# A change to a kernel

A Trainium2 kernel in raw Bass. Each change is traced through the code before it is run; then its result is given, and at the end why.

## The inputs

From the reference program:

~~~python
D_MODEL = 1024
BATCH = 1
SEQ = 1024
DEPTH = 2
DEC_BATCH = 8
DEC_SEQ = 4
PAST_LEN = 2048
PAGE_SIZE = 128
HEAD_DIM = 64
A_HEADS = 4
A_KV_HEADS = 2
IDX_HEADS = 4
IDX_DIM = 64
TOPK_MAX = 256
Q_BLOCK = 128
B_HEADS = 4
B_DK = 64
B_DV = 64
C_HEADS = 4
C_PATTERNS = ((128, 1), (512, 4), (2048, 16))
C_MAX_WINDOW = 2048
D_HEADS = 4
RET_DECAY_BASE = 5.0
ROPE_BASE = 10000.0
LIN_CHUNK = 64
N_BUCKETS = 32
MAX_DISTANCE = 2048
D_FF = -(-8 * D_MODEL // (3 * 256)) * 256
EPS = 1e-6
NEG_BIG = -1e30
F_FLOOR = 1e-30
D_IN = sum(w for _, w in IN_SPLITS)
MIX_WIDTH = (A_HEADS + C_HEADS + D_HEADS) * HEAD_DIM + B_HEADS * B_DV
kernel_name = 'hymba_style_dsa_hgrn2_dilated_retention_step'
F32 = jnp.float32
_drawn_inputs = setup_inputs
def setup_inputs(seed: int = 0) -> dict:
    key = jax.random.key(seed)
    ks = jax.random.split(key, 20)
    n_pages = PAST_LEN // PAGE_SIZE
    n_used = DEC_BATCH * n_pages
    n_pool = n_used + (n_used + 3) // 4
    c_buf = min(C_MAX_WINDOW, PAST_LEN)
    nrm = lambda k, shape, s: s * jax.random.normal(k, shape, F32)
    page_table = jax.random.permutation(ks[7], n_pool)[:n_used].reshape(DEC_BATCH, n_pages).astype(jnp.int32)
    return {
        'x_prompt': nrm(ks[0], (BATCH, SEQ, D_MODEL), 1.0),
        'x_sample': nrm(ks[1], (DEC_BATCH, DEC_SEQ, D_MODEL), 1.0),
        'cache_a_kv': nrm(ks[2], (DEPTH, n_pool, PAGE_SIZE, 2, A_KV_HEADS, HEAD_DIM), 1.0),
        'cache_a_kidx': nrm(ks[3], (DEPTH, n_pool, PAGE_SIZE, IDX_DIM), 1.0),
        'cache_c_kv': nrm(ks[4], (DEPTH, DEC_BATCH, c_buf, 2, C_HEADS, HEAD_DIM), 1.0),
        'state_hgrn': nrm(ks[5], (DEPTH, DEC_BATCH, B_HEADS, B_DK, B_DV), 1.0),
        'state_ret': nrm(ks[6], (DEPTH, DEC_BATCH, D_HEADS, HEAD_DIM, HEAD_DIM), 1.0),
        'page_table': page_table,
        'norm_mix': 1.0 + nrm(ks[8], (DEPTH, D_MODEL), 0.05),
        'w_in': nrm(ks[9], (DEPTH, D_MODEL, D_IN), D_MODEL ** -0.5),
        'hgrn_lb_logits': nrm(ks[10], (DEPTH, B_HEADS * B_DK), 1.0),
        'hgrn_norm': 1.0 + nrm(ks[11], (DEPTH, B_DV), 0.05),
        'rel_bias': nrm(ks[12], (N_BUCKETS, A_HEADS + C_HEADS), 0.1),
        'w_out': nrm(ks[13], (DEPTH, MIX_WIDTH, D_MODEL), MIX_WIDTH ** -0.5),
        'norm_ffn': 1.0 + nrm(ks[14], (DEPTH, D_MODEL), 0.05),
        'w_gate': nrm(ks[15], (DEPTH, D_MODEL, D_FF), D_MODEL ** -0.5),
        'w_up': nrm(ks[16], (DEPTH, D_MODEL, D_FF), D_MODEL ** -0.5),
        'w_down': nrm(ks[17], (DEPTH, D_FF, D_MODEL), D_FF ** -0.5),
        'norm_final': 1.0 + nrm(ks[18], (D_MODEL,), 0.05),
    }
def setup_inputs(seed=0):
    import zlib
    import numpy as np
    out = dict(_drawn_inputs(seed))
    spreads = {}
    factors = {'rel_bias': 4.374}
    for name, (base, spread) in spreads.items():
        noise = np.random.default_rng([zlib.crc32(name.encode()), seed]).standard_normal(out[name].shape)
        drawn = base * np.exp(spread * noise) if base else spread * noise
        out[name] = jnp.asarray(drawn.astype(out[name].dtype))
    for name, factor in factors.items():
        out[name] = (out[name] * factor).astype(out[name].dtype)
    return out
~~~

## The kernel

This version passes the check below. Parts that the changes do not touch are left out, as marked.

~~~python
from contextlib import ExitStack
import math
import numpy as np
import concourse.bass as bass
from concourse import mybir
F32 = mybir.dt.float32
F32R = mybir.dt.float32r
BF16 = mybir.dt.bfloat16
U32 = mybir.dt.uint32
I32 = mybir.dt.int32
ALU = mybir.AluOpType
ACT = mybir.ActivationFunctionType
AX = mybir.AxisListType.X
P = 128
D = 1024
DEPTH = 2
SEQ = 1024
NB, NT = 8, 4
NS = NB * NT
TT = SEQ + NS
KR = D // P
NCH, CW = 3, TT // 3
TILES = SEQ // P
PAST, PAGE, NPAGE, POOL = 2048, 128, 16, 160
E = 64
# ... lines 26 to 36 left out
NSLOT = 4
J_A, J_B, J_CV, J_C, J_D, J_OUT, J_GU = 0, 7, 15, 17, 21, 29, 37
PART = 6
# ... lines 40 to 46 left out
C_ONES, C_BD = _take(P), _take(P)
# ... lines 48 to 51 left out
C_EBD = _take(2 * 16)
# ... lines 53 to 61 left out
XO, MIX, AQ, AV, BI, CR, CV, SC, SS, QZA, WORK = (
    0, 8448, 16896, 20064, 21252, 23556, 27780, 30084, 35332, 34308, 37412)
SQ, ACC, VAR = (33664, 8448), (35776, 10560), (33664, 11616)
# ... lines 65 to 76 left out
QF, KG, TB, ATT_B, ATT_D = AQ, AQ + 2 * TT, WKEY, 12672, AQ
ZB, ZI = AQ, MIX + 6 * TT
XPART = [0, 3, 5, 7, KR]
TW = [0, 528, 264, 128, 64, 32, 16, 8]
KT = SC
ST, SIN, VB, KTS, ATS = KT + 2048, KT + 3072, KT + 4096, KT + 6144, KT + 6400
DILB, QZC, OSC = SC + 2816, [SC + 1280, SC + 1984], [AQ + 4 * CK, AQ + 4 * CK + 256]
# ... lines 84 to 89 left out
STAGE = [10496, 34308, 34308 + 9 * P]
STAGED = [0, 0, 1, 2, 1, 2, 1, 2]
# ... lines 92 to 99 left out
def build(nc, xT, wjobs, gains, consts, bits_u, ropet, decays, onehot, linemask, relb, lblog, ptab,
# ... lines 101 to 103 left out
    with ctx:
        def sb(name, shape, dt=F32, stack=ctx):
            return stack.enter_context(nc.sbuf_tensor(name, shape, dt))
        with ExitStack() as once:
            Hn = sb("Hn", [P, KR, TT], F32, once)
            WS = sb("WS", [P, NSLOT, SLOT], F32, once)
            U = sb("U", [P, WORK], F32, once)
        HnR = sb("HnR", [P, KR, TT], F32R)
        WSR = sb("WSR", [P, NSLOT, SLOT], F32R)
        sb("U_0", [P, HNH])
        HNHR = sb("HNHR", [P, KR, TT], F32R)
        HDHR = sb("HDHR", [P, PART * TT], F32R)
        HDLR = sb("HDLR", [P, PART * TT], F32R)
        WHR = sb("WHR", [P, NSLOT, 1024], F32R)
        sb("U_1", [P, WORK - SIL])
        X = U[:, XO:XO + KR * TT].rearrange("p (r t) -> p r t", t=TT)
# ... lines 120 to 129 left out
        PS = ctx.enter_context(nc.psum_tensor("PS", [P, 8, 512], F32))
        PSF = PS[:, :, :].rearrange("p b n -> p (b n)")
# ... lines 132 to 145 left out
        iq_in = {n: ctx.enter_context(nc.semaphore(f"iq_in{n}")) for n in range(4, NB)}
# ... lines 147 to 159 left out
        w_in = [ctx.enter_context(nc.semaphore(f"w_in{i}")) for i in range(NSLOT)]
        layer_sems = []
        def sem(name):
            s = ctx.enter_context(nc.semaphore(name))
            layer_sems.append(s)
            return s
        nrm_sq, nrm_acc, nrm_sum, nrm_inv, nrm_done = map(
            sem, ("nrm_sq", "nrm_acc", "nrm_sum", "nrm_inv", "nrm_done"))
        pj_ps, pj_ev = sem("pj_ps"), sem("pj_ev")
        pd_ps, pd_ev, pd_in, pd_rot, pd_val, pd_gate = (
            sem(f"pd_{q}") for q in ("ps", "ev", "in", "rot", "val", "gate"))
        pd_st = [sem(f"pd_st{i}") for i in range(3)]
        out_dma, x_out, x_in = sem("out_dma"), sem("x_out"), sem("x_in")
        sc_ps, sc_relu, sc_acc = sem("sc_ps"), sem("sc_relu"), sem("sc_acc")
        iqz0, iqz = sem("iqz0"), sem("iqz")
        ik_in = [sem(f"ik_in{i}") for i in range(4)]
        ss_ps, ss_relu, ss_wsel, ss_sum, ss_done = map(sem, ("ss_ps", "ss_relu", "ss_wsel", "ss_sum", "ss_done"))
        bi_in = [sem("bi_in0"), sem("bi_in1")]
        at_qk, at_add, at_exp, at_rc, at_tr, at_pt, at_pv, at_rb, at_mix = map(
            sem, ("at_qk", "at_add", "at_exp", "at_rc", "at_tr", "at_pt", "at_pv", "at_rb", "at_mix"))
        qz0, qz = sem("qz0"), sem("qz")
        kp_in = [sem("kp_in0"), sem("kp_in1"), sem("kp_in2")]
        vp_in = [sem("vp_in0"), sem("vp_in1"), sem("vp_in2")]
        cb_in = [sem(f"cb_in{i}") for i in range(4)]
# ... lines 184 to 189 stand in the diff
        g_qf, g_z, g_att, g_msk, g_msa, g_sat = map(
            sem, ("g_qf", "g_z", "g_att", "g_msk", "g_msa", "g_sat"))
        g_ready, g_tr, g_kn, g_kv, g_s, g_in, g_vb = map(
            sem, ("g_ready", "g_tr", "g_kn", "g_kv", "g_s", "g_in", "g_vb"))
        g_sin, g_skv, g_sst, g_o, g_sq, g_mean, g_cen, g_inv, g_gate, g_mix = map(
            sem, ("g_sin", "g_skv", "g_sst", "g_o", "g_sq", "g_mean", "g_cen", "g_inv", "g_gate", "g_mix"))
        gu_ps, gu_silu, gu_h = sem("gu_ps"), sem("gu_silu"), sem("gu_h")
        w_split, dn_ps, dn_add = sem("w_split"), sem("dn_ps"), sem("dn_add")
        sbias_in = sem("sbias_in")
        def cst(c, n):
            return CT[:, c:c + n]
        ident = cst(C_ID, P)
        def rows(base, n):
            return U[:, base:base + n * TT].rearrange("p (r t) -> p r t", t=TT)
        aq, iq, br, cr = rows(AQ, 3), rows(IQ, 3), rows(BR, 6), rows(CR, 4)
# ... lines 205 to 207 left out
        dr, zd, gate_d = Hn[:, 0:4, :], Hn[:, 4:8, :], Hn[:, 4:6, :]
        ndv = U[:, NDV:NDV + 2048].rearrange("p (i c) -> p i c", c=256)
        vown = (nbi[0:NS, 8, :], U[0:NS, DOWN:DOWN + 256])
        mixall = rows(MIX, KR)
        mixa, mixb, mixc, mixd = (mixall[:, 2 * m:2 * m + 2, :] for m in range(4))
# ... lines 213 to 228 left out
        LB, OML, EPSC = sm[:, 83:85], sm[:, 85:87], sm[:, 90:91]
# ... lines 230 to 233 left out
        NRM = ((nrm_sq, nrm_acc, nrm_sum, nrm_inv, 0), (nrm_sq, nrm_acc, nrm_sum, nrm_inv, 1),
               (first_sq, first_acc, first_sum, first_inv, 0))
        NRM_AT = (0, 1, 1)
        GFIN = GN[:, 2 * KR * DEPTH:2 * KR * DEPTH + KR]
        def slot(j, n):
# ... lines 239 to 247 stand in the diff
        proj = []
        for r in range(3):
            proj.append((J_A + r, "T", iq[:, r, :], 128))
# ... lines 251 to 284 left out
        UNITS = [(0, i) for i in range(TILES)] + [(1, i) for i in reversed(range(TILES))]
        GROUPS = [(u, hh, g) for u, (_, i) in enumerate(UNITS) for hh in range(2) for g in range((i + 4) // 4)]
        NU, NG = len(UNITS), len(GROUPS)
# ... lines 288 to 298 left out
        def att_units(k):
            at = (ATT_B, ATT_D)[k]
# ... lines 301 to 305 left out
        blk = [f0]
# ... lines 307 to 316 left out
        def pages(eng, L, pool_ap, dst, done, n, part=0):
# ... lines 318 to 320 left out
            for p in range(NPAGE):
                o = dst + p * PAGE
                eng.dma_start(U[part:part + pool_ap.shape[1], o:o + PAGE],
                              pool_ap[bass.ds(places[p] + L * POOL, 1)].rearrange("a p n -> (a p) n")
                              ).then_inc(done, 16)
        @block.gpsimd
        def _(pool):
# ... lines 328 to 331 left out
            with pool.Fori(0, DEPTH) as L:
                def load(j, n, used):
                    pool.wait_ge(*slot_used(used))
                    pool.dma_start(slot(j % NJOBS, n), wjobs[bass.ds(L * NJOBS + j, 1), :, 0:n].rearrange(
                        "a p n -> (a p) n")).then_inc(w_in[j % NJOBS % NSLOT], 16)
# ... lines 337 to 343 left out
                    pages(pool, L, v_pool, KB[n % 3], vq_in[n], n)
                def index_keys(n):
                    if n == 7:
# ... lines 347 to 353 stand in the diff
                    elif j == J_D + 4:
                        keys(3)
                        keys(5)
                    elif j == J_D + 5:
                        keys(7)
                    elif j == J_D + 6:
                        values(0)
                    elif j == J_D + 7:
                        values(3)
                        values(5)
                    elif j == J_OUT:
                        values(7)
                    load(j, job_floats(j), j - NSLOT)
                for i in range(NSLOT):
                    load(NJOBS + i, job_floats(i), max(j for j in range(NJOBS) if j % NSLOT == i))
# ... lines 369 to 375 left out
        def _(sp):
            sp.dma_start(PT[:, :], ptab).then_inc(ptab_in, 16)
            for i in range(4):
                part = slice(XPART[i], XPART[i + 1])
                sp.dma_start(X[:, part, :], xT[:, part, :]).then_inc(x_ld[i], 16)
            sp.wait_ge(ptab_in, 16)
            with sp.Fori(0, DEPTH) as L:
# ... lines 383 to 386 left out
                def store(dst, src):
                    sp.dma_start(dst, src).then_inc(out_dma, 16)
                    outs[0] += 1
                def bias_tiles(k, p):
                    for hh, h in enumerate(PAIRS[k][p]):
                        o = BIAS[k][p] + hh * SEQ
                        sp.dma_start(U[:, o:o + SEQ], btile[4 * k + h]).then_inc(bi_in[p], 16)
# ... lines 394 to 433 left out
                bias_tiles(0, 1)
                def cached(pool_ap, n, dst):
                    sp.dma_start(dst, pool_ap[bass.ds(L * NB + n, 1)].rearrange("a p n -> (a p) n")).then_inc(cb_in[n % 4], 16)
# ... lines 437 to 443 left out
                sp.wait_ge(as_k, NB + 4)
                for n in range(4, NB):
                    cached(ckT, n, held(n))
                sp.wait_ge(at_mix, NU)
                sp.dma_start(U[:, SIN:SIN + 1024], lay(sh)).then_inc(st_in, 16)
# ... lines 449 to 458 stand in the diff
                sp.dma_start(U[:, SIN_T:SIN_T + TT], ropet[:, TT:2 * TT]).then_inc(tab_in, 16)
# ... lines 460 to 466 stand in the diff
                for n in range(4, NB):
                    cached(cv, n, U[:, VC[n - 4]:VC[n - 4] + 2 * CK])
                sp.wait_ge(out_dma, 144)
                sp.wait_ge(at_mix, 2 * NU)
                sp.dma_start(U[:, SIN:SIN + 1024], lay(sr)).then_inc(st_in, 16)
                sp.dma_start(U[0:NS, DOWN:DOWN + 256].rearrange("p (r c) -> p r c", r=2), dval[0:NS, :, 8 * P:9 * P]
                             ).then_inc(pd_val, 16)
                sp.wait_ge(as_v, 2 * NB)
                sp.wait_ge(g_ready, 2)
                for r in range(2):
                    sp.dma_start(ndv[:, :, r * P:(r + 1) * P],
                                 dval[:, r, 0:8 * P].rearrange("p (i c) -> p i c", c=P)).then_inc(pd_val, 16)
                sp.wait_ge(as_mix, 2)
                sp.dma_start(X[:, 0:4, :], xres[:, 0:4, :]).then_inc(x_in, 16)
                sp.wait_ge(g_sat, 2)
                sp.dma_start(gate_d, dtok[:, 4:6, :]).then_inc(pd_gate, 16)
                sp.wait_ge(g_mix, 1)
                sp.dma_start(X[:, 4:8, :], xres[:, 4:8, :]).then_inc(x_in, 16)
                sp.wait_ge(g_sst, 2)
# ... lines 486 to 493 left out
            sp.dma_start(yT, Hn[:, :, :]).then_inc(out_dma, 16)
            sp.wait_ge(out_dma, 16)
        @block.tensor
        def _(pe):
# ... lines 498 to 503 left out
            def norm_sums(which):
                _, acc, done, _, base = NRM[which]
# ... lines 506 to 782 left out
            def gla(k, steps):
# ... lines 784 to 805 left out
                def products(r):
                    for c in range(TILES):
                        for a in range(2):
                            h = a + 2 * r
                            m = mm(PS[a * 64:a * 64 + 64, 5 - r, c * 64:(c + 1) * 64],
                                   klt[:, r, c, a * 64:a * 64 + 64], nbd[:, c, h * 64:(h + 1) * 64],
                                   start=True, stop=True, skip_group_check=True)
                    m.then_inc(g_kv, 1)
# ... lines 814 to 856 left out
                if k == 0:
                    pe.wait_ge(g_z, 14)
                pe.wait_ge(g_kn, 3 * k + 1)
# ... lines 860 to 864 left out
                pe.wait_ge(g_kn, 3 * k + 2)
# ... lines 866 to 868 left out
                m.then_inc(g_tr, 1)
# ... lines 870 to 876 left out
                for n in range(NB):
                    for h in range(H):
                        a, r = (h % 2) * 64, h // 2
                        so = SIN + n * P + r * 64
                        m = mm(PS[a:a + 64, 6, r * NS + n * NT:r * NS + (n + 1) * NT], U[a:a + 64, so:so + 64],
                               qe[a:a + 64, r, SEQ + n * NT:SEQ + (n + 1) * NT], start=False, stop=True,
                               skip_group_check=True)
                m.then_inc(g_sin, 1)
                pe.wait_ge(g_s, k + 1)
                for c in range(1, TILES):
# ... lines 887 to 890 left out
                m.then_inc(g_in, 1)
                pe.wait_ge(g_kn, 3 * k + 3)
                pe.wait_ge(g_vb, k + 1)
                for h in range(H):
                    a, r = (h % 2) * 64, h // 2
# ... lines 896 to 914 stand in the diff
                        pe.wait_ge(nrm_done, ready + k // 4 + 1)
                    mm(out, w(k)[0], x(k)[0], start=k == 0, stop=False)
                for k in range(n):
# ... lines 918 to 920 left out
                return i
            def halves(j):
                hi = WHR[:, j % NSLOT, :]
# ... lines 924 to 946 stand in the diff
                    for c in range(NCH):
                        t = 3 * r + c
                        if r == 0:
                            pe.wait_ge(dn_add, f * (3 * KR) + (3 * KR - 3 if c == 0 else 3 * KR))
                        pe.wait_ge(gu_h, f * (3 * PART) + t + 1)
                        def x(k):
                            return HNHR[:, k, c * CW:(c + 1) * CW], HnR[:, k, c * CW:(c + 1) * CW]
                        for b, j in enumerate((jg, ju)):
                            if c == 0:
                                pe.wait_ge(w_split, f * PJ + 2 * r + b + 1)
                            i = split_products(PS[:, 2 * (t % 3) + b, 0:CW], halves(j), x, KR,
                                               2 * NCH + 2 * c if r == 0 and b == 0 else None)
# ... lines 959 to 972 left out
            with pe.Fori(0, DEPTH) as L:
# ... lines 974 to 986 left out
                sample_a(L)
                pe.wait_ge(as_mix, 1)
                attend(0, qa, ka, lambda h, j: na[:, j, (h // 2) * 64:(h // 2) * 64 + 64])
# ... lines 990 to 996 stand in the diff
                def kc(h, o, w):
                    a = (h % 2) * 64
                    return cr[a:a + 64, 2 + h // 2, o:o + w]
                attend(1, qc, kc, lambda h, j: ncv[:, j, h * 64:(h + 1) * 64])
# ... lines 1001 to 1008 stand in the diff
                    ffn_part(f, PART)
                ffn_part(NPART, LASTR)
# ... lines 1011 to 1015 left out
        def _(act):
            def copy(out, in_):
                return act.activation(out, in_, ACT.Copy)
            def table(f, n):
                act.activation(sm[:, 152 + n:153 + n], EPSC, f)
# ... lines 1021 to 1025 left out
            def norm_squares(which, ready):
                sq, acc, _, _, base = NRM[which]
                at, tot = SQ[NRM_AT[which]], ACC[NRM_AT[which]]
                for m in range(KR):
                    if m < KR - 1:
# ... lines 1031 to 1034 left out
                        act.activation(U[:, o:o + TT], X[:, m, :], ACT.Square).then_inc(sq, 1)
                        continue
                    act.wait_ge(acc, 9 * base + m - 2)
                    for c in range(NCH):
                        ready(3 * m + c + 1)
                        o = at + (m % 2) * TT + c * CW
                        act.activation(U[:, o:o + CW], X[:, m, c * CW:(c + 1) * CW], ACT.Square).then_inc(sq, 1)
            def norm_inverse(which):
                _, _, done, inv, base = NRM[which]
                o = VAR[NRM_AT[which]]
                table(ACT.Ln, which)
                for c in range(NCH):
                    act.wait_ge(done, NCH * base + c + 1)
                    act.activation(U[:, o + c * CW:o + (c + 1) * CW], PS[:, (6 + c) % 8, 0:CW], ACT.Ln, bias=EPSC,
                                   scale=1.0 / D)
# ... lines 1050 to 1072 left out
            def project(nos):
                for n in nos:
# ... lines 1075 to 1077 left out
                    scale = E ** -0.5 if j in (J_A + 4, J_A + 5, J_C, J_C + 1) else 1.0
# ... lines 1079 to 1122 left out
            def spread_q(k):
                act.wait_ge(qz0, k + 1)
                for h in range(H):
                    if k == 0:
                        a, at, src = (h // 2) * 64, QZA, aq[:, h % 2, :]
                    else:
                        a, at, src = (h % 2) * 64, QZC[h // 2], cr[:, h // 2, :]
# ... lines 1130 to 1153 left out
            def retain(i, chunks=range(NCH)):
                at = STAGE[STAGED[i]]
# ... lines 1156 to 1174 left out
            def sample_a():
# ... lines 1176 to 1197 left out
                copy(U[:, SP:SP + 256], PS[:, 1, 0:256]).then_inc(as_os, 1)
# ... lines 1199 to 1204 left out
                i.then_inc(as_mix, 1)
                retain(7, (1, 2))
            def c_exp():
                act.wait_ge(as_max, 2)
                act.activation(HLOG, HLOG, ACT.Exp, bias=SMX, scale=-E ** -0.5, accum_out=SRS).then_inc(as_exp, 1)
            def c_turn():
                act.wait_ge(as_tr, 6)
                copy(U[:, CPT[0]:CPT[0] + 512], PS[:, 4, :]).then_inc(as_pt, 1)
# ... lines 1213 to 1215 left out
                copy(U[0:NS, CPT[7]:CPT[7] + P], PS[0:NS, 5, 384:512]).then_inc(as_pt, 1)
            def c_out(half):
                act.wait_ge(as_v, NB + 4 * half + 4)
                copy(U[:, OSC[half]:OSC[half] + 256], PS[:, (7, 4)[half], 0:256]).then_inc(as_os, 1)
            def c_mix():
                act.wait_ge(as_ot, 2)
                for h in range(H):
                    r, a = h // 2, (h % 2) * 64
                    o = r * P + NT * h
                    i = copy(tokens(mixc[:, r, :])[a:a + 64], pairs(PS[a:a + 64, 5, o:o + 1], 272))
                i.then_inc(as_mix, 1)
            def evict_b():
                att = att_units(0)
                for s in range(NB_DVE, len(STEPS_B)):
                    l, r, _ = STEPS_B[s]
                    w, n = 1 << (l - 1), 1 << (7 - l)
                    act.wait_ge(g_att, s + 1)
                    if s < NB_DVE + 2:
                        act.wait_ge(g_msk, s - 1)
                    prod = PSF[:, 1024 * (s % 3):1024 * (s % 3 + 1)].rearrange("p (g n w) -> p g n w", n=n, w=w)
                    dst = att[:, r].rearrange("p a c t -> p (a c) t")
                    for b in range(n):
# ... lines 1238 to 1259 stand in the diff
                act.activation(rows(ZB, 2), mixb, ACT.Square).then_inc(g_sq, 1)
                act.activation(br[:, 4:6, :], br[:, 4:6, :], ACT.Silu).then_inc(g_gate, 1)
                c_out(0)
                act.activation(sm[:, 159:160], EPSC, ACT.Exp)
                act.wait_ge(g_mean, 1)
                for c, b in enumerate((1, 3, 6)):
                    copy(z1[:, 0, c * CW:(c + 1) * CW], PS[:, b, 0:CW])
                copy(z1[:, 1, 0:2 * CW].rearrange("p (c w) -> p c w", w=CW), PS[:, 4:6, 0:CW])
                copy(z1[:, 1, 2 * CW:TT], PS[:, 7, 0:CW])
            def inverse_b():
                z1 = rows(ZI, 2)
                act.activation(z1, z1, ACT.Ln, bias=EPSC)
                act.drain()
# ... lines 1273 to 1289 stand in the diff
                    act.activation(U[:, SIL + (t % 3) * CW:SIL + (t % 3 + 1) * CW], PS[:, 2 * (t % 3), 0:CW],
                                   ACT.Silu).then_inc(gu_silu, 1)
            with act.Fori(0, DEPTH) as L:
# ... lines 1293 to 1303 left out
                act.activation(br[:, 0:2, :], br[:, 0:2, :], ACT.Silu).then_inc(g_act, 1)
# ... lines 1305 to 1307 left out
                act.wait_ge(pd_st[1], 64)
                attend(0)
                act.drain()
# ... lines 1311 to 1327 stand in the diff
                norm_squares(0, lambda n: act.wait_ge(wo_add, n))
                norm_inverse(0)
                table(ACT.Silu, 5)
                with act.Fori(0, NPART) as f:
                    gates(f, PART)
# ... lines 1333 to 1340 left out
        def _(v):
            tt, ts, stt = v.tensor_tensor, v.tensor_scalar, v.scalar_tensor_tensor
            def gather(which, m):
                sq, acc, _, _, base = NRM[which]
                at, tot = SQ[NRM_AT[which]], ACC[NRM_AT[which]]
                if m < KR - 1:
                    v.wait_ge(sq, 10 * base + m + 1)
                    o = at + (m % 2) * TT
                    tt(out=U[:, tot:tot + TT], in0=U[:, tot:tot + TT], in1=U[:, o:o + TT], op=ALU.add).then_inc(acc, 1)
                    return
                v.drain()
                for c in range(NCH):
# ... lines 1353 to 1355 left out
                    tt(out=t, in0=t, in1=U[:, o:o + CW], op=ALU.add).then_inc(acc, 1)
# ... lines 1357 to 1361 left out
            tt(out=lbd, in0=LBL[:, :, :], in1=bc(lbm, 2, DEPTH), op=ALU.subtract).then_inc(lb_step, 1)
# ... lines 1363 to 1365 left out
            for q in range(5):
                v.wait_ge(line_ps, q + 1)
                tt(out=U[0:8, LSUM + q * 436:LSUM + (q + 1) * 436], in0=PS[0:8, 1 + q, 0:436],
                   in1=U[0:8, INIT + LINE + q * 436:INIT + LINE + (q + 1) * 436], op=ALU.add).then_inc(line_sb, 1)
# ... lines 1370 to 1389 left out
            def halve(hi, lo, x):
                v.tensor_copy(hi, x)
                v.drain()
                return tt(out=lo, in0=x, in1=hi.bitcast(F32), op=ALU.subtract)
# ... lines 1394 to 1557 left out
            def sample_a():
# ... lines 1559 to 1561 left out
                ts(SMX, SMX, -E ** -0.5, None, ALU.mult).then_inc(as_max, 1)
                v.wait_ge(as_exp, 1)
                norm_rows()
            def norm_rows():
                v.reciprocal(SRC, SRS)
                v.drain()
                ts(DG(0), ident, SRC, None, ALU.mult).then_inc(as_dg, 1)
            def c_max():
# ... lines 1570 to 1573 left out
                ts(SMX, SMX, E ** -0.5, None, ALU.mult).then_inc(as_max, 1)
            def split_out(L, m):
                j = J_OUT + m
                loaded(v, L, j)
                if m >= NSLOT:
                    v.wait_ge(wo_ps, 3 * (m - NSLOT + 1))
                halve(out_hi(m), WSR[:, j % NSLOT, 0:1024], slot(j, 1024)).then_inc(wo_split, 1)
            def split_mix(k):
                halve(mix_hi(k), HNHR[:, k, :], mixall[:, k, :]).then_inc(mx_split, 1)
            def add_out(L):
                v.wait_ge(x_in, 32)
                for m in range(KR):
                    if 2 <= m < 6:
                        split_out(L, m + 2)
                    for c in range(NCH):
# ... lines 1589 to 1595 stand in the diff
                    if m == KR - 2:
                        v.wait_ge(out_dma, 176)
# ... lines 1598 to 1617 stand in the diff
                        prod = PS[:, 5 - r, c * 64:(c + 1) * 64]
                        if c == 0:
                            i = v.tensor_copy(sts[:, c, r, :], prod)
                        else:
                            i = stt(out=sts[:, c, r, :], in0=sts[:, c - 1, r, :], scalar=ebp[r][c], in1=prod,
                                    op0=ALU.mult, op1=ALU.add)
# ... lines 1624 to 1639 stand in the diff
                    ts(f0[:, r, :], f0[:, r, :], OML[:, r:r + 1], LB[:, r:r + 1], ALU.mult, ALU.add)
                v.drain()
                ts(f0, f0, F_FLOOR, None, ALU.max)
            def gla_b():
# ... lines 1644 to 1648 left out
                def diagonal(s, r, half):
                    v.wait_ge(g_att, s + 1)
                    tt(out=att[:, r, :, 4 * half:4 * half + 4, :],
                       in0=PSF[:, 1024 * (s % 3):1024 * (s % 3 + 1)].rearrange("p (a c t) -> p a c t", a=2, c=4),
                       in1=bc(bc(cst(C_ID, P), 1, 4), 1, 2), op=ALU.mult).then_inc(g_msk, 1)
# ... lines 1654 to 1660 left out
                def update(l, r):
                    w, n = 1 << (l - 1), TT if l < 3 else SEQ
                    qs, ks = (x[:, r, 0:n].rearrange("p (n s w) -> p n s w", s=2, w=w) for x in (qf, kg))
                    b = blk[l - 1][:, r, 0:n // w]
                    tt(out=qs[:, :, 1, :], in0=qs[:, :, 1, :], in1=bc(b[:, 0::2], 2, w), op=ALU.mult)
                    tt(out=ks[:, :, 0, :], in0=ks[:, :, 0, :], in1=bc(b[:, 1::2], 2, w), op=ALU.mult
                       ).then_inc(g_z, 1)
# ... lines 1668 to 1704 left out
            def gate_b():
                v.wait_ge(g_sq, 1)
                v.wait_ge(g_gate, 1)
                stt(out=mixb, in0=mixb, scalar=HG, in1=br[:, 4:6, :], op0=ALU.mult, op1=ALU.mult).then_inc(g_gated, 1)
            def finish_b():
                v.wait_ge(g_inv, 1)
                tt(out=mixb, in0=mixb, in1=rows(ZI, 2), op=ALU.mult).then_inc(g_mix, 1)
                v.drain()
# ... lines 1713 to 1723 left out
            def decay_d():
                v.drain()
                for dst, zr, c0, c1 in ((kld, 2, C_KD, C_KDS), (qed, 0, C_QD, C_QDS)):
                    for r in range(2):
                        for lo, w, n, c in ((0, P, TILES, c0), (SEQ, NT, NB, c1)):
                            i = tt(out=dst[:, r, lo:lo + n * w].rearrange("p (c w) -> p c w", w=w),
                                   in0=zd[:, zr + r, lo:lo + n * w].rearrange("p (c w) -> p c w", w=w),
                                   in1=bc(CT[:, c + r * w:c + (r + 1) * w], 1, n), op=ALU.mult)
                    i.then_inc(g_dec, 1)
            def gla_d():
# ... lines 1734 to 1736 left out
                for s, (_, r, half) in enumerate(STEPS_D):
                    v.wait_ge(g_att, len(STEPS_B) + s + 1)
                    tt(out=att[:, r, :, 4 * half:4 * half + 4, :],
                       in0=PSF[:, 1024 * (s % 3):1024 * (s % 3 + 1)].rearrange("p (a c t) -> p a c t", a=2, c=4),
                       in1=bc(dec[:, r], 2, 4), op=ALU.mult).then_inc(g_msk, 1)
                for a in range(2):
                    i = tt(out=ats[:, a::2, :], in0=PS[0:NS, 6 + a, 0:2 * NS].rearrange("p (r t) -> p r t", r=2),
                           in1=U[0:NS, DEC + H * P:DEC + DECAYS].rearrange("p (h t) -> p h t", h=H)[:, a::2, :],
                           op=ALU.mult)
# ... lines 1746 to 1769 stand in the diff
                halve(WHR[:, j % NSLOT, 0:n], WSR[:, j % NSLOT, 0:n], slot(j, n)
                      ).then_inc(w_split, 1)
            def ffn_part(L, f, n):
                for r in range(n):
# ... lines 1774 to 1776 left out
                    for c in range(NCH):
                        t = 3 * r + c
                        v.wait_ge(gu_silu, f * (3 * PART) + t + 1)
                        hi = HDHR[:, t * CW:(t + 1) * CW]
                        lo = HDLR[:, t * CW:(t + 1) * CW]
                        x = U[:, HT + (t % 3) * CW:HT + (t % 3 + 1) * CW]
                        tt(out=x, in0=PS[:, 2 * (t % 3) + 1, 0:CW], in1=U[:, SIL + (t % 3) * CW:SIL + (t % 3 + 1) * CW],
                           op=ALU.mult)
                        v.drain()
                        halve(hi, lo, x).then_inc(gu_h, 1)
                for i in (2, 3):
                    split_weights(L, f, 2 * n + i, n * P)
                for m in range(KR):
                    for c in range(NCH):
                        v.wait_ge(dn_ps, f * (3 * KR) + 3 * m + c + 1)
                        xx = X[:, m, c * CW:(c + 1) * CW]
                        tt(out=xx, in0=PS[:, 3 * (m % 2) + c, 0:CW], in1=xx, op=ALU.add).then_inc(dn_add, 1)
# ... lines 1794 to 1803 left out
            with v.Fori(0, DEPTH) as L:
# ... lines 1805 to 1813 left out
                ts(OML, LB, -1.0, 1.0, ALU.mult, ALU.add)
                score()
                select()
# ... lines 1817 to 1833 stand in the diff
                v.drain().then_inc(dn_add, 3 * KR)
                norm_apply(0, GFFN, True, lambda c: (nrm_inv, c + 1))
                for i in (2, 3):
# ... lines 1837 to 1851 left out
def _constants():
# ... lines 1853 to 1864 left out
    ts, tt = tok[:, None], tok[None]
# ... lines 1866 to 1883 left out
    rows = 8 * ((ht // NT == head[None]) & (ht % NT == p[None] % NT))
# ... lines 1885 to 1921 left out
def _layout(inp):
# ... lines 1923 to 1926 left out
    for j0, cols in _columns().items():
        for q, c in enumerate(cols):
            part = w_in[:, :, :, c].transpose(0, 2, 1, 3)
# ... lines 1930 to 1956 left out
    st = lambda a: a.reshape(DEPTH, NB, 2, P, E).transpose(0, 3, 1, 2, 4).reshape(DEPTH, P, 1024)
# ... lines 1958 to 1989 left out
    sp = lambda a: a.reshape(DEPTH, 2, E, 2, E).transpose(0, 3, 1, 2, 4).reshape(DEPTH, 1, H, E, E)
# ... lines 1991 to 1995 left out
~~~

## The check

Each version is built for the chip and then run in the instruction-level simulator with its race detector on. The run must end, and the outputs must be finite and agree with the reference within bounds. A version can fail by a data race, a semaphore race, a deadlock, NaN or inf, wrong values, a read of memory that it has not written, or a refusal by the build. The simulator fills memory that was never written with NaN and refuses most reads of bytes that still belong to an earlier tile.

## Change 1, to the kernel above

~~~diff
--- before.py
+++ after.py
@@ -184,6 +184,7 @@
         as_l1 = sem("as_l1")
         as_k, as_qk, as_max, as_exp, as_dg, as_tr, as_pt, as_v, as_os, as_ot, as_mix = map(
             sem, ("as_k", "as_qk", "as_max", "as_exp", "as_dg", "as_tr", "as_pt", "as_v", "as_os", "as_ot", "as_mix"))
+        mp_split = sem("mp_split")
         wo_ps, wo_add, wo_split, mx_split = map(sem, ("wo_ps", "wo_add", "wo_split", "mx_split"))
         tab_in, dec_in, st_in = sem("tab_in"), sem("dec_in"), sem("st_in")
         g_act, g_dec, g_gated = sem("g_act"), sem("g_dec"), sem("g_gated")
@@ -239,9 +240,18 @@
             return WS[:, j % NSLOT, 0:n]
         def out_hi(m):
             s = m % NSLOT
-            return HDHR[:, 4 * TT + s * 1024:4 * TT + (s + 1) * 1024] if s < 2 else HDLR[:, (s - 2) * 1024:(s - 1) * 1024]
+            if s < 2:
+                return HnR[:, 6:8, :].rearrange("p r t -> p (r t)")[:, s * 1024:(s + 1) * 1024]
+            return HDHR[:, 4 * TT + (s - 2) * 1024:4 * TT + (s - 1) * 1024]
         def mix_hi(k):
-            return HDLR[:, 2048 + k * TT:2048 + (k + 1) * TT] if k < 4 else HDHR[:, (k - 4) * TT:(k - 3) * TT]
+            return HDLR[:, 2048 + k * TT:2048 + (k + 1) * TT] if k < 4 else \
+                HDLR[:, 2048 - TT:2048] if k == 4 else HDHR[:, (k - 5) * TT:(k - 4) * TT]
+        MEAN_AT, VAR_AT = ((6, 7), (0, 2), (1, 3)), ((4, 5), (6, 7), (0, 2))
+        UNIT_AT = (1, 3, 4, 5, 6, 7, 0, 2)
+        def pair(at):
+            return PS[:, at[0]:at[1] + 1:at[1] - at[0], 0:CW]
+        def part(c):
+            return slice(c * CW, (c + 1) * CW)
         SLOT_SUM = [16 * ((NJOBS - 1 - i) // NSLOT + 1) for i in range(NSLOT)]
         def loaded(eng, L, j, more=0):
             eng.wait_ge(w_in[j % NSLOT], L * SLOT_SUM[j % NSLOT] + 16 * (j // NSLOT + 1) + more * 16)
@@ -347,7 +357,17 @@
                         pool.wait_ge(nrm_done, 6)
                         pool.wait_ge(x_out, 16)
                     pages(pool, L, ikT, IKB[n % NIK], iq_in[n], n, 64)
+                def split_mix(k):
+                    hi = mix_hi(k)
+                    pool.tensor_copy(hi, mixall[:, k, :])
+                    pool.drain()
+                    pool.tensor_tensor(out=HNHR[:, k, :], in0=mixall[:, k, :], in1=hi.bitcast(F32), op=ALU.subtract
+                                       ).then_inc(mp_split, 1)
                 for j in range(NSLOT, NJOBS):
+                    if j == J_OUT + NSLOT:
+                        pool.wait_ge(at_mix, 2 * NU)
+                        for k in range(2):
+                            split_mix(k)
                     if j == NSLOT:
                         for n in range(4, NB):
                             index_keys(n)
@@ -449,10 +469,14 @@
                 sp.wait_ge(as_k, 2 * NB)
                 for n in range(4):
                     cached(cv, n, held(n))
+                sp.wait_ge(g_att, 4)
+                sp.wait_ge(g_qf, 1)
+                bias_tiles(1, 0)
+                sp.wait_ge(g_z, 2)
+                bias_tiles(1, 1)
                 sp.wait_ge(g_sst, 1)
                 store(lay(hgP), U[:, ST + 7 * P:ST + 8 * P])
                 store(lay(hgS), U[:, SIN:SIN + 1024])
-                bias_tiles(1, 0)
                 sp.wait_ge(as_v, NB + 4)
                 sp.dma_start(dr, dtok[:, 0:4, :]).then_inc(pd_in, 16)
                 sp.dma_start(U[:, COS:COS + TT], ropet[:, 0:TT]).then_inc(tab_in, 16)
@@ -460,7 +484,6 @@
                 for o in range(0, P, 64):
                     for a, z in ((0, 32), (32, 0)):
                         sp.dma_start(zd[o + z:o + z + 32], dtok[o + a:o + a + 32, 0:4, :]).then_inc(pd_rot, 16)
-                bias_tiles(1, 1)
                 sp.dma_start(U[:, DEC:DEC + DECAYS], decays).then_inc(dec_in, 16)
                 sp.wait_ge(g_gated, 1)
                 sp.wait_ge(g_mean, 1)
@@ -896,19 +919,29 @@
                     m = mm(PS[a:a + 64, 4 + r, :], U[0:NS, KTS + r * P + a:KTS + r * P + a + 64],
                            U[0:NS, VB + h * 512:VB + (h + 1) * 512], start=True, stop=True, skip_group_check=True)
                 m.then_inc(g_skv, 1)
-            def head_mean(k, src, ready, done, times, banks=((0, 1, 2), (3, 4, 5))):
-                pe.wait_ge(*ready)
-                if k == 1:
-                    pe.wait_ge(g_sst, 2)
+            def head_mean_b():
+                at = ((1, 3, 6), (4, 5, 7))
+                pe.wait_ge(g_sq, 1)
                 for r in range(2):
-                    if k == 0 and r == 1:
+                    if r == 1:
                         pe.wait_ge(g_sst, 1)
                     for c in range(NCH):
-                        if banks[r][c] == 7:
+                        if at[r][c] == 7:
                             pe.wait_ge(as_os, 2)
-                        m = mm(PS[:, banks[r][c], 0:CW], cst(C_BD, P), src[:, r, c * CW:(c + 1) * CW],
-                               start=True, stop=True)
-                m.then_inc(done, 1)
+                        m = mm(PS[:, at[r][c], 0:CW], cst(C_BD, P), rows(ZB, 2)[:, r, part(c)], start=True, stop=True)
+                m.then_inc(g_mean, 1)
+            def head_norm_d():
+                for c in range(NCH):
+                    pe.wait_ge(g_o, 2 if c == 0 else 3)
+                    for r in range(2):
+                        m = mm(PS[:, MEAN_AT[c][r], 0:CW], cst(C_BD, P), mixd[:, r, part(c)], start=True, stop=True)
+                    m.then_inc(g_mean, 1)
+                pe.wait_ge(g_sst, 2)
+                for c in range(NCH):
+                    pe.wait_ge(g_sq, 2 + c)
+                    for r in range(2):
+                        m = mm(PS[:, VAR_AT[c][r], 0:CW], cst(C_BD, P), Hn[:, r, part(c)], start=True, stop=True)
+                    m.then_inc(g_mean, 1)
             def split_products(out, w, x, n, ready=None):
                 for k in range(n):
                     if ready is not None and k % 4 == 0:
@@ -924,23 +957,35 @@
                 lo = WSR[:, j % NSLOT, 0:1024]
                 return lambda k: (hi[:, k * P:(k + 1) * P], lo[:, k * P:(k + 1) * P])
             def project_out(L):
-                pe.wait_ge(g_inv, 2)
-                for m in range(KR):
-                    pe.wait_ge(wo_split, m + 1)
+                def products(u, ks):
+                    m, c = u // NCH, u % NCH
                     hi, lo = out_hi(m), WSR[:, (J_OUT + m) % NSLOT, 0:1024]
-                    for c in range(NCH):
-                        u = 3 * m + c
-                        if u >= 6:
-                            pe.wait_ge(wo_add, u - 5)
-                        t = slice(c * CW, (c + 1) * CW)
-                        for k in range(KR):
-                            if u == 0:
-                                pe.wait_ge(mx_split, k + 1)
-                            w = slice(k * P, (k + 1) * P)
-                            mm(PS[:, u % 6, 0:CW], hi[:, w], mix_hi(k)[:, t], start=k == 0, stop=False)
-                            mm(PS[:, u % 6, 0:CW], hi[:, w], HNHR[:, k, t], start=False, stop=False)
-                            i = mm(PS[:, u % 6, 0:CW], lo[:, w], mix_hi(k)[:, t], start=False, stop=k == KR - 1)
-                        i.then_inc(wo_ps, 1)
+                    out = PS[:, UNIT_AT[u % 8], 0:CW]
+                    for k in ks:
+                        if u == 0 and k < 2:
+                            pe.wait_ge(mp_split, k + 1)
+                        elif u == 0 and k < 6:
+                            pe.wait_ge(mx_split, k - 1)
+                        w = slice(k * P, (k + 1) * P)
+                        mm(out, hi[:, w], mix_hi(k)[:, part(c)], start=k == 0, stop=False)
+                        mm(out, hi[:, w], HNHR[:, k, part(c)], start=False, stop=False)
+                        i = mm(out, lo[:, w], mix_hi(k)[:, part(c)], start=False, stop=k == KR - 1)
+                    return i
+                pe.wait_ge(g_cen, 3)
+                pe.wait_ge(wo_split, 1)
+                for u in range(2):
+                    products(u, range(6))
+                for c in range(NCH):
+                    if c == 2:
+                        pe.wait_ge(g_inv, 2)
+                        products(c, range(6))
+                    pe.wait_ge(mx_split, 5 + c)
+                    products(c, range(6, KR)).then_inc(wo_ps, 1)
+                for u in range(NCH, NCH * KR):
+                    pe.wait_ge(wo_split, u // NCH + 1)
+                    if u >= 8:
+                        pe.wait_ge(wo_add, u - 7)
+                    products(u, range(KR)).then_inc(wo_ps, 1)
             def ffn_part(f, n):
                 for r in range(n):
                     jg, ju = J_GU + 2 * r, J_GU + 2 * r + 1
@@ -990,7 +1035,7 @@
                 pe.wait_ge(at_mix, NU)
                 gla(0, STEPS_B)
                 c_values(range(4), 7)
-                head_mean(0, rows(ZB, 2), (g_sq, 1), g_mean, 1, ((1, 3, 6), (4, 5, 7)))
+                head_mean_b()
                 def qc(h, o, w):
                     a = (h % 2) * 64
                     return cr[a:a + 64, h // 2, o:o + w]
@@ -1001,8 +1046,7 @@
                 pe.wait_ge(at_mix, 2 * NU)
                 c_values(range(4, NB), 4)
                 gla(1, STEPS_D)
-                head_mean(1, mixd, (g_o, 2), g_mean, 2)
-                head_mean(1, Hn[:, 0:2, :], (g_sq, 2), g_mean, 3)
+                head_norm_d()
                 project_out(L)
                 norm_sums(0)
                 with pe.Fori(0, NPART) as f:
@@ -1238,22 +1282,36 @@
                         p = 2 * w * b
                         i = copy(dst[p:p + w, :, p + w:p + 2 * w], prod[p:p + w, :, b, :])
                     i.then_inc(g_msa, 1)
-            def states(k):
+            def states_b():
                 for r in range(2):
-                    act.wait_ge(g_tr, 3 * k + r + 1)
+                    act.wait_ge(g_tr, r + 1)
                     copy(U[:, KT + r * 1024:KT + (r + 1) * 1024], PSF[:, 3072:4096]).then_inc(g_kn, 1)
-                act.wait_ge(g_tr, 3 * k + 3)
+                act.wait_ge(g_tr, 3)
                 copy(U[0:NS, KTS:KTS + 256], PS[0:NS, 7, 0:256]).then_inc(g_kn, 1)
-                mix = (mixb, mixd)[k]
-                act.wait_ge(g_sin, k + 1)
-                if k == 1:
-                    act.wait_ge(g_mix, 1)
+                act.wait_ge(g_sin, 1)
                 for r in range(2):
-                    copy(mix[:, r, SEQ:TT], PS[:, 6, r * NS:(r + 1) * NS])
-                act.wait_ge(g_in, k + 1)
+                    copy(mixb[:, r, SEQ:TT], PS[:, 6, r * NS:(r + 1) * NS])
+                act.wait_ge(g_in, 1)
                 for r in range(2):
-                    i = copy(mix[:, r, 0:SEQ], PSF[:, 1024 * r:1024 * (r + 1)])
+                    i = copy(mixb[:, r, 0:SEQ], PSF[:, 1024 * r:1024 * (r + 1)])
                 i.then_inc(g_o, 1)
+            def states_d():
+                for r in range(2):
+                    act.wait_ge(g_tr, r + 4)
+                    copy(U[:, KT + r * 1024:KT + (r + 1) * 1024], PSF[:, 3072:4096]).then_inc(g_kn, 1)
+                inverse_b()
+                act.wait_ge(g_tr, 6)
+                copy(U[0:NS, KTS:KTS + 256], PS[0:NS, 7, 0:256]).then_inc(g_kn, 1)
+                act.wait_ge(pd_gate, 16)
+                act.activation(gate_d, gate_d, ACT.Silu).then_inc(g_gate, 1)
+                table(ACT.Ln, 4)
+                act.wait_ge(g_mix, 1)
+                act.wait_ge(g_sin, 2)
+                for r in range(2):
+                    copy(mixd[:, r, SEQ:TT], PS[:, 6, r * NS:(r + 1) * NS])
+                act.wait_ge(g_in, 2)
+                for half in range(2):
+                    copy(mixd[:, :, half * 512:(half + 1) * 512], PS[:, half:half + 3:2, :]).then_inc(g_o, 1)
             def norm_b():
                 z1 = rows(ZI, 2)
                 act.drain()
@@ -1273,17 +1331,15 @@
                 act.activation(z1, z1, ACT.Exp, scale=-0.5).then_inc(g_inv, 1)
             def finish_d():
                 z0, z1 = Hn[:, 0:2, :], Hn[:, 2:4, :]
-                act.wait_ge(g_cen, 1)
-                act.activation(z0, mixd, ACT.Square).then_inc(g_sq, 1)
-                act.wait_ge(pd_gate, 16)
-                act.activation(gate_d, gate_d, ACT.Silu).then_inc(g_gate, 1)
-                table(ACT.Ln, 4)
-                act.wait_ge(g_mean, 3)
-                for r in range(2):
-                    act.activation(z1[:, r, :].rearrange("p (c w) -> p c w", w=CW), PS[:, 3 * r:3 * r + 3, 0:CW],
-                                   ACT.Ln, bias=EPSC)
+                for c in range(NCH):
+                    act.wait_ge(g_cen, c + 1)
+                    act.activation(z0[:, :, part(c)], mixd[:, :, part(c)], ACT.Square).then_inc(g_sq, 1)
+                for c in range(NCH):
+                    act.wait_ge(g_mean, 5 + c)
+                    act.activation(z1[:, :, part(c)], pair(VAR_AT[c]), ACT.Ln, bias=EPSC)
                 act.drain()
-                act.activation(z1, z1, ACT.Exp, scale=-0.5).then_inc(g_inv, 1)
+                for c in range(NCH):
+                    act.activation(z1[:, :, part(c)], z1[:, :, part(c)], ACT.Exp, scale=-0.5).then_inc(g_inv, 1)
             def gates(f, n):
                 for t in range(3 * n):
                     act.wait_ge(gu_ps, f * (3 * PART) + t + 1)
@@ -1311,17 +1367,15 @@
                 c_exp()
                 c_turn()
                 evict_b()
-                states(0)
+                states_b()
                 norm_b()
                 attend(1)
                 c_out(1)
                 c_mix()
-                act.drain()
-                inverse_b()
                 act.wait_ge(out_dma, 144)
                 act.drain()
                 act.wait_ge(g_ready, 2)
-                states(1)
+                states_d()
                 finish_d()
                 act.wait_ge(g_mix, 2)
                 act.wait_ge(out_dma, 176)
@@ -1589,7 +1643,7 @@
                         u = 3 * m + c
                         v.wait_ge(wo_ps, u + 1)
                         xx = X[:, m, c * CW:(c + 1) * CW]
-                        tt(out=xx, in0=PS[:, u % 6, 0:CW], in1=xx, op=ALU.add).then_inc(wo_add, 1)
+                        tt(out=xx, in0=PS[:, UNIT_AT[u % 8], 0:CW], in1=xx, op=ALU.add).then_inc(wo_add, 1)
                     if m >= 2:
                         v.drain()
                         gather(0, m - 1)
@@ -1598,20 +1652,13 @@
                         split_weights(L, 0, 0, 1024)
                 gather(0, KR - 1)
                 split_weights(L, 0, 1, 1024)
-            def states(k):
-                if k == 0:
-                    ebp = [[blk[7][:, r, c:c + 1] for c in range(TILES)] for r in range(2)]
-                    ebs = [blk[2][:, r, 256:264] for r in range(2)]
-                else:
-                    eb = cst(C_EBD, 32).rearrange("p (r c) -> p r c", r=2)
-                    ebp = [[eb[:, r, c:c + 1] for c in range(TILES)] for r in range(2)]
-                    ebs = [eb[:, r, 8:16] for r in range(2)]
-                    v.wait_ge(pd_val, 48)
+            def own_values(k):
                 for h in range(H):
                     i = tt(out=U[0:NS, VB + h * 512:VB + (h + 1) * 512].rearrange("p (n e) -> p n e", n=NB),
                            in0=bc(vown[k][:, h * 64:(h + 1) * 64], 1, NB),
                            in1=bc(CT[0:NS, C_NM:C_NM + NB], 2, 64), op=ALU.mult)
                 i.then_inc(g_vb, 1)
+            def chain(k, ebp):
                 v.wait_ge(g_kv, 2 * k + 2)
                 for c in range(TILES):
                     for r in range(2):
@@ -1624,16 +1671,36 @@
                     if c == TILES - 1:
                         i.then_inc(g_s, 1)
                     v.drain()
+            st = U[:, SIN:SIN + 1024].rearrange("p (n r e) -> p n r e", n=NB, r=2)
+            def decay_old(k, ebs):
                 v.wait_ge(g_sin, k + 1)
-                st = U[:, SIN:SIN + 1024].rearrange("p (n r e) -> p n r e", n=NB, r=2)
                 for r in range(2):
                     tt(out=st[:, :, r, :], in0=st[:, :, r, :], in1=bc(ebs[r], 2, 64), op=ALU.mult)
                 v.drain()
+            def add_new(k):
                 v.wait_ge(g_skv, k + 1)
                 for r in range(2):
                     i = tt(out=st[:, :, r, :], in0=PS[:, 4 + r, :].rearrange("p (n e) -> p n e", n=NB),
                            in1=st[:, :, r, :], op=ALU.add)
                 i.then_inc(g_sst, 1)
+            def states_b():
+                own_values(0)
+                chain(0, [[blk[7][:, r, c:c + 1] for c in range(TILES)] for r in range(2)])
+                decay_old(0, [blk[2][:, r, 256:264] for r in range(2)])
+                add_new(0)
+            def states_d(L):
+                eb = cst(C_EBD, 32).rearrange("p (r c) -> p r c", r=2)
+                v.wait_ge(pd_val, 48)
+                own_values(1)
+                split_out(L, 0)
+                chain(1, [[eb[:, r, c:c + 1] for c in range(TILES)] for r in range(2)])
+                decay_old(1, [eb[:, r, 8:16] for r in range(2)])
+                finish_b()
+                for k in range(2, 4):
+                    split_mix(k)
+                add_new(1)
+                v.wait_ge(as_mix, 2)
+                split_mix(4)
             def decay_b():
                 v.wait_ge(g_act, 2)
                 for r in range(2):
@@ -1746,24 +1813,24 @@
                 i.then_inc(g_sat, 1)
             def finish_d(L):
                 z1 = Hn[:, 2:4, :]
+                for c in range(NCH):
+                    v.wait_ge(g_mean, 2 + c)
+                    stt(out=mixd[:, :, part(c)], in0=pair(MEAN_AT[c]), scalar=-1.0, in1=mixd[:, :, part(c)],
+                        op0=ALU.mult, op1=ALU.add).then_inc(g_cen, 1)
                 v.wait_ge(g_in, 2)
-                for k in range(4, 6):
-                    split_mix(k)
-                v.wait_ge(g_mean, 2)
-                for r in range(2):
-                    m3 = mixd[:, r, :].rearrange("p (c w) -> p c w", w=CW)
-                    i = stt(out=m3, in0=PS[:, 3 * r:3 * r + 3, 0:CW], scalar=-1.0, in1=m3, op0=ALU.mult, op1=ALU.add)
-                i.then_inc(g_cen, 1)
-                for m in range(4):
+                split_mix(5)
+                v.wait_ge(g_sq, 4)
+                v.wait_ge(g_gate, 2)
+                tt(out=mixd, in0=mixd, in1=gate_d, op=ALU.mult)
+                split_out(L, 1)
+                for c in range(NCH):
+                    v.wait_ge(g_inv, 2 + c)
+                    tt(out=mixd[:, :, part(c)], in0=mixd[:, :, part(c)], in1=z1[:, :, part(c)], op=ALU.mult)
+                    v.drain()
+                    hi = HDHR[:, TT:3 * TT].rearrange("p (r t) -> p r t", t=TT)[:, :, part(c)]
+                    halve(hi, HNHR[:, 6:8, part(c)], mixd[:, :, part(c)]).then_inc(mx_split, 1)
+                for m in range(2, 4):
                     split_out(L, m)
-                v.wait_ge(g_inv, 2)
-                tt(out=mixd, in0=mixd, in1=z1, op=ALU.mult)
-                v.drain()
-                v.wait_ge(g_gate, 2)
-                tt(out=mixd, in0=mixd, in1=gate_d, op=ALU.mult).then_inc(g_mix, 1)
-                v.drain()
-                for k in range(6, 8):
-                    split_mix(k)
             def split_weights(L, f, i, n):
                 j = J_GU + i
                 loaded(v, L, j, f * (PJ // NSLOT))
@@ -1817,17 +1884,12 @@
                 decay_b()
                 attend(0)
                 gla_b()
-                states(0)
+                states_b()
                 gate_b()
                 attend(1)
                 decay_d()
                 gla_d()
-                for k in range(2):
-                    split_mix(k)
-                finish_b()
-                for k in range(2, 4):
-                    split_mix(k)
-                states(1)
+                states_d(L)
                 finish_d(L)
                 add_out(L)
                 v.drain().then_inc(gu_h, 3)
~~~

### Trace

1. The hunks in order.
   - Semaphore `mp_split` is added through `sem`.
   - `out_hi` and `mix_hi` move. `MEAN_AT`, `VAR_AT`, `UNIT_AT`, `pair` and `part` appear.
   - Pool gains `split_mix` for k = 0, 1 before load `J_OUT + NSLOT`.
   - SP issues `bias_tiles(1, 0)` and `bias_tiles(1, 1)` earlier, behind `g_att` 4, `g_qf` 1 and `g_z` 2.
   - PE: `head_mean` splits into `head_mean_b` and `head_norm_d`, and `project_out` rotates over 8 banks with rows 6 and 7 last.
   - ACT: `states` splits into `states_b` and `states_d` (which takes in `inverse_b` and the gate Silu), and `finish_d` works per third.
   - DVE: the `add_out` bank, `own_values`, `chain`, `decay_old`, `add_new`, `states_d` and a rewritten `finish_d`.
   - The main loops of PE, ACT and DVE call the new functions.

2. Counts of `g_o`, `g_mean`, `g_cen`, `g_sq` and `g_inv`.
   - `g_o`: `states_b` gives 1, and the two halves of `states_d` give 2 and 3. PE waits for 2 for columns 0..351 (half 0 covers 0..511) and for 3 for the other thirds. Columns 1024..1055 were copied earlier on ACT, whose queue is strict FIFO.
   - `g_mean`: 1 from B, then 2, 3, 4 (means) and 5, 6, 7 (variances). DVE waits for `2 + c` and ACT for `5 + c`.
   - `g_cen`: 1, 2, 3. `g_sq`: 1 from B, then 2, 3, 4, and PE waits for `2 + c`.
   - `g_inv`: 1 from `inverse_b`, then 2, 3, 4, and DVE waits for `2 + c`. These agree.

3. PSUM banks of the D norm.
   - The intra and inter result sits in banks 0..3. `PS[:, half:half + 3:2, :]` reads (0, 2), then (1, 3).
   - Mean c=0 uses (6, 7) after `g_o` 2, which follows the bank 6 sample copies and the bank 7 `KTS` copy. Means c=1 and c=2 use (0, 2) and (1, 3) after `g_o` 3.
   - Variance c=0 uses (4, 5). Does `add_new(1)` still read them? `pe.wait_ge(g_sst, 2)` stands before it.
   - Variance c=1 uses (6, 7) after `g_sq` 3, hence after `g_cen` 2. Variance c=2 uses (0, 2) after `g_sq` 4. Both mean reads are over.

4. Projection banks.
   - Units 0, 1, 2 use banks 1, 3, 4. Units 0 and 1 start after `g_cen` 3, so the mean reads of banks 1 and 3 are done. Unit 2 waits for `g_inv` 2, which follows the ACT Ln reads of all the variance banks, bank 4 among them.
   - Unit 3 goes to bank 5, and units 4..7 go to 6, 7, 0, 2, behind the same wait. Unit 8 returns to bank 1 and waits for `wo_add` 1. Unit 23 (bank 2) waits for 16, where unit 15, its predecessor in that bank, has been added.

5. Split counts.
   - `mx_split`: DVE splits k = 2, 3, 4, 5, giving 1..4, and PE waits for `k - 1` = 1..4. The three thirds of rows 6 and 7 give 5, 6, 7, and PE waits for `5 + c`.
   - `mp_split` is 1 and 2. At c = 0 and 1 the first six rows were already issued, and c = 2 issues its own, so each unit has one `start=k == 0` and one stop.

6. New positions of the halves.
   - `mix_hi(4)` is `HDLR` 992..2048, just below `mix_hi(0)` at 2048. `mix_hi(5)`, `(6)` and `(7)` are `HDHR` 0..3168, and the view `HDHR[:, TT:3 * TT]` in `finish_d` matches rows 6 and 7. `out_hi(2)` and `(3)` are `HDHR` 4224..6272, inside 6336.
   - `out_hi(0)` and `(1)` lie in Hn rows 6, 7, which were D's key rows in `zd`. `split_out(L, 0)` comes after `gla_d`, whose DVE waits cover every D score step and the sample scores.
   - Does `mix_hi(5)` overwrite `ATT_D` too early? `v.wait_ge(g_in, 2)` stands before `split_mix(5)`.

7. Pool split. It reads `mixa` after `at_mix` 2*NU. Sample columns of `mixa` come from ACT (`as_mix` 1), which PE awaited before `attend(0)`. Operands are SBUF, which GPSIMD may access (the Trainium skill, GPSIMD Engine Reference), and each core stays in its own partitions, with a drain between the copy and the subtraction. The load of job 33 was not needed before this point, so no cycle arises here.

8. Cross-engine order in `states_d`.
   - ACT copies for `g_kn` 4 and 5, runs `inverse_b` (`g_inv` 1), then makes `g_kn` 6, then waits for `pd_gate` 16. SP issues that load after `as_mix` 2 and `g_sat` 2, both already reached upstream.
   - ACT then waits for `g_mix` 1. DVE gives it in `finish_b` after `g_kv` 4 and `g_sin` 2, which need `g_kn` 4 and 5. No cycle here either.

9. SP bias tiles. Their addresses relative to other data rest on `BIAS` and block tables that stand in left-out lines. The new waits name B's first masks and two update steps. Nothing printed shows an overlap.

10. DVE `finish_d`, first to last.
    - `g_sq` 4 precedes the multiply by `gate_d`, so ACT's Square reads of `mixd` are over. `split_out(L, 1)` contains a drain, then each third is multiplied, drained and halved.
    - Which increments did the removed block carry? It held `tt(out=mixd, in0=mixd, in1=gate_d, op=ALU.mult).then_inc(g_mix, 1)`. The replacement is `tt(out=mixd, in0=mixd, in1=gate_d, op=ALU.mult)` with no increment.

11. Users of `g_mix`.
    - The increments printed are `finish_b`'s `then_inc(g_mix, 1)` and the removed one. The new total per layer is 1.
    - Waits: SP `g_mix` 1 before `X[:, 4:8, :]`, ACT `g_mix` 1 in `states_d`, and the ACT main loop, where after `finish_d()` the unchanged line `act.wait_ge(g_mix, 2)` remains.
    - Does some new line supply the second? The rewritten thirds increment `mx_split`, the subtractions of the mean `g_cen`, and the exponentials `g_inv`. None touches `g_mix`. In the passing code value 2 was exactly `finish_b` plus the old `finish_d`; a hidden third increment is not shown by anything.

12. Following that wait. ACT stops at `g_mix` 2 in the first layer, so `norm_squares(0, ...)` never issues and its `nrm_sq` increments never come. DVE in `add_out` reaches `gather(0, m - 1)`, waits on `sq`, and stops. PE then lacks `wo_add` for later units and stops as well. No engine downstream can raise `g_mix`.

13. Weighing. The counts and banks of the norm, the split rows and the pool work close on printed lines; the bias tiles' places are open but show no fault. The missing second `g_mix` increment is met on every schedule in layer 0. The forecast is a hang at `act.wait_ge(g_mix, 2)`.

Verdict before the run: it deadlocks (chance of passing: 4 in 100).

### Result

The version deadlocked.

~~~text
DeadlockException: Deadlock detected!
simulate(): machine quiescent with 6 timeline(s) still parked — deadlock:
  Core 0: DVE waits for ACT, ACT waits for DVE.
  The program has branches, so an instruction said to be still to come may never run.
  Core 0: DVE is stuck at I-16311 (TensorTensor, kernel.py:1403): nrm_sq (Sem136) is 0 and must be >= 2. ACT I-14493 (Activation, kernel.py:1079) would add 1, but comes 1 instruction after I-14492, where ACT is stuck; 19 more instructions would add to it.
  Core 0: ACT is stuck at I-14492 (EventSemaphore, just before kernel.py:1079): g_mix (Sem237) is 1 and must be >= 2. DVE I-16221 (TensorTensor, kernel.py:1778) adds 1 on each pass of its loop, and DVE is stuck in that loop at I-16311.
  Core 0: SP is stuck at I-7371 (EventSemaphore, just before kernel.py:514): layer_done (Sem117) is 0 and must be >= 4. PL I-3821 (Drain, just after kernel.py:345) would add 1, but comes 159 instructions after I-17468, where PL is stuck; 3 more instructions would add to it.
  Core 0: PE is stuck at I-11201 (EventSemaphore, just before kernel.py:970): wo_split (Sem207) is 5 and must be >= 6. DVE I-16190 (TensorTensor, kernel.py:1447) adds 1 on each pass of its loop, and DVE is stuck in that loop at I-16311; 7 more instructions would add to it.
  Core 0: PL is stuck at I-17468 (FusedRegOps, just before kernel.py:345): wo_ps (Sem205) is 15 and must be >= 18. PE I-10859 (Matmult, kernel.py:972) adds 1 on each pass of its loop, and PE is stuck in that loop at I-11201; 23 more instructions would add to it.
~~~

## Trying a fix

Steps 10 to 12 of the trace found this. ACT is parked with `g_mix` (Sem237) at 1 and needing 2, while DVE needs `nrm_sq` 2 and sees 0. The repair can supply one second increment per layer; the multiply by `gate_d` executes once and carried it before.

~~~diff
--- before.py
+++ after.py
@@ -1822,5 +1822,5 @@
                 v.wait_ge(g_sq, 4)
                 v.wait_ge(g_gate, 2)
-                tt(out=mixd, in0=mixd, in1=gate_d, op=ALU.mult)
+                tt(out=mixd, in0=mixd, in1=gate_d, op=ALU.mult).then_inc(g_mix, 1)
                 split_out(L, 1)
                 for c in range(NCH):
~~~

`g_mix` reaches 2 once per layer, so ACT can start the squares. The increment follows `finish_b`'s increment and drain on DVE, so the waits for 1 stay sound. It no longer marks the finished product, but each `norm_squares` wait on `wo_add` follows `finish_d` on DVE. The norm sums in banks 6, 7 and 0 should follow the last additions. A second fault in the bias addresses or the later phases remains possible, though SP has passed those loads. Chance of passing: 86 in 100.

The patched version passed the check.

The pass confirms that one increment on the `gate_d` multiply brings `g_mix` to 2 in each of the two layers; it does not show that the bias tiles' new places were tested alone, and the patched version was not run on a chip. The patch cures the fault and keeps the change. It gives up a little meaning: value 2 now comes before the last product by `z1`.

## Why change 1 failed

The rule, from the code, is that a wait needs its count to be produced; the Trainium skill's page on debugging hangs lists unsatisfiable semaphore waits as a cause, so a chip would hang too (not run). Before the change, the final multiply of `mixd` in the old `finish_d` supplied the second count.

The trace in hindsight. Steps 10 to 12 decided it: the increment lost with the removed multiply, against the surviving wait for 2.

Step 12 is false in "PE then lacks `wo_add` for later units": when DVE stops it has added units 0 to 8, so `wo_add` is 9, and unit 15 needs only 8. PE stops on `wo_split`, 5 against 6.

Step 9 is false in "The new waits name B's first masks": `g_att` is what DVE waits for before masking; the masks raise `g_msk`.

The deadlock settles that no third increment of `g_mix` hides in left-out lines. Step 9's bias tile places, and parts of steps 6 and 8, rested on left-out lines; the patched version keeps those moves, so the check accepts them.

To carry over. When a block that carries increments is rewritten, list every increment the removed lines carried and recount each surviving wait on those semaphores, including waits outside the diff's changed lines.
